# A change to a kernel

A Trainium2 kernel in Tile for eight cores. Each change is traced through the code before it is run; then its result is given, and at the end why.

## The inputs

From the reference program:

~~~python
D_MODEL = 1024
BATCH = 1
SEQ = 512
DEPTH = 1
N_HEADS_ATTN = 8
HEAD_DIM = 64
V_DIM = 2 * HEAD_DIM
QK_WIDTH = N_HEADS_ATTN * 2 * HEAD_DIM
ATTN_WIDTH = N_HEADS_ATTN * V_DIM
Q_BLOCK = 128
N_BUCKETS = 32
MAX_DISTANCE = 128
CONV_WIDTH = D_MODEL
CONV_K = 3
IN_SPLITS = (QK_WIDTH, 2 * QK_WIDTH, 2 * QK_WIDTH + ATTN_WIDTH,
             2 * QK_WIDTH + ATTN_WIDTH + CONV_WIDTH,
             2 * QK_WIDTH + ATTN_WIDTH + 2 * CONV_WIDTH,
             2 * QK_WIDTH + ATTN_WIDTH + 3 * CONV_WIDTH,
             2 * QK_WIDTH + ATTN_WIDTH + 3 * CONV_WIDTH + D_MODEL)
IN_COLS = 2 * QK_WIDTH + ATTN_WIDTH + 3 * CONV_WIDTH + 2 * D_MODEL
N_GROUPS = 4
EXPERTS_PER_GROUP = 8
N_EXPERTS = N_GROUPS * EXPERTS_PER_GROUP
TOP_K_IN_GROUP = 2
D_EXPERT = 512
EXPERT_BLOCK = 128
LN_EPS = 1e-5
DN_ALPHA = (2 * DEPTH) ** 0.25
DN_BETA = (8 * DEPTH) ** -0.25
kernel_name = "hybrid_diffattn_shortconv_hmoe_deepnorm"
_drawn_inputs = setup_float32
def setup_float32(seed: int = 0) -> dict:
    key = jax.random.key(0)
    ks = jax.random.split(key, 24)
    def nrm(k, shape, scale):
        return jax.random.normal(k, shape, jnp.float32) * scale
    L, D = DEPTH, D_MODEL
    return {
        "x": nrm(ks[0], (BATCH, SEQ, D), 1.0),
        "ln0_g": 1.0 + nrm(ks[1], (D,), 0.02),
        "ln0_b": nrm(ks[2], (D,), 0.02),
        "rel_table": nrm(ks[3], (N_BUCKETS, N_HEADS_ATTN), 0.5),
        "w_in": nrm(ks[4], (L, D, IN_COLS), D ** -0.5),
        "gate_b": nrm(ks[5], (L, 2, D), 0.1),
        "lam_vecs": nrm(ks[6], (L, 4, HEAD_DIM), 0.1),
        "subln_g": 1.0 + nrm(ks[7], (L, V_DIM), 0.02),
        "w_attn_proj": nrm(ks[8], (L, ATTN_WIDTH, D), ATTN_WIDTH ** -0.5),
        "conv_w": nrm(ks[9], (L, CONV_K, CONV_WIDTH), CONV_K ** -0.5),
        "w_conv_proj": nrm(ks[10], (L, CONV_WIDTH, D), CONV_WIDTH ** -0.5),
        "w_out": nrm(ks[11], (L, D, D), D ** -0.5 * DN_BETA),
        "ln1_g": 1.0 + nrm(ks[12], (L, D), 0.02),
        "ln1_b": nrm(ks[13], (L, D), 0.02),
        "w_rg": nrm(ks[14], (L, D, N_GROUPS), D ** -0.5),
        "b_rg": nrm(ks[15], (L, N_GROUPS), 0.01),
        "w_re": nrm(ks[16], (L, D, N_EXPERTS), D ** -0.5),
        "b_re": nrm(ks[17], (L, N_EXPERTS), 0.01),
        "w1": nrm(ks[18], (L, N_EXPERTS, D, D_EXPERT), D ** -0.5),
        "w3": nrm(ks[19], (L, N_EXPERTS, D, D_EXPERT), D ** -0.5),
        "w2": nrm(ks[20], (L, N_EXPERTS, D_EXPERT, D), D_EXPERT ** -0.5 * DN_BETA),
        "ln2_g": 1.0 + nrm(ks[21], (L, D), 0.02),
        "ln2_b": nrm(ks[22], (L, D), 0.02),
    }
def setup_float32(seed=0):
    import zlib
    import numpy as np
    out = dict(_drawn_inputs(seed))
    spreads = {}
    factors = {'gate_b': 3.258,
     'subln_g': 8.0,
     'b_rg': 192.974,
     'b_re': 21.298,
     'ln2_g': 20.432,
     'ln2_b': 21.196}
    for name, (base, spread) in spreads.items():
        noise = np.random.default_rng([zlib.crc32(name.encode()), seed]).standard_normal(out[name].shape)
        drawn = base * np.exp(spread * noise) if base else spread * noise
        out[name] = __import__('jax').numpy.asarray(drawn.astype(out[name].dtype))
    for name, factor in factors.items():
        out[name] = (out[name] * factor).astype(out[name].dtype)
    return out
def setup_inputs():
    return {k: jnp.asarray(v).astype(jnp.bfloat16) for k, v in setup_float32(0).items()}
~~~

## The kernel

This version passes the check below. Parts that the changes do not touch are left out, as marked.

~~~python
import numpy as np
import ml_dtypes
import concourse.bass as bass
from concourse import mybir
BF = mybir.dt.bfloat16
F32 = mybir.dt.float32
ALU = mybir.AluOpType
AF = mybir.ActivationFunctionType
AX = mybir.AxisListType
ALPHA = 2.0 ** 0.25
EPS = 1e-5
GROUPS = [list(range(8))]
def input_shard_spec():
    return {"rel_table": (None, ("core_a", "core_b", "hbm")), "x": (None, ("core_a", "core_b", "hbm"), None)}
def _bucket_onehot():
    oh = np.zeros((33, 640), np.float32)
    for u in range(640):
        rel = 511 - u
        if rel < 0:
            oh[32, u] = 1.0
            continue
        if rel < 16:
            b = rel
        else:
            v = np.float32(np.log(np.float32(rel) / np.float32(16))) / np.float32(np.log(8.0)) * np.float32(16)
            b = min(16 + int(v), 31)
        oh[b, u] = 1.0
    return oh
def _constants():
    cb = np.zeros((128, 512), np.float32)
    cb[:, 0:128] = np.eye(128)
    cb[:, 128:256] = np.eye(128)[::-1]
    cb[:, 256:384] = np.triu(np.ones((128, 128)), 1)
    cb[:, 384:512] = 1.0
    cf = np.zeros((128, 128 * 3 + 16), np.float32)
    cf[:, 0:128] = np.eye(128)
    i = np.arange(128)
    cf[:, 128:256] = (i[:, None] + 64) % 128 == i[None, :]
    cf[:, 256:384] = ALPHA * np.eye(128)
    cf[:, 384:400] = np.tile(np.arange(4) * 128.0 + 1.0, 4)[None, :]
    return cb.astype(ml_dtypes.bfloat16), cf
def kernel(tc, ins, outs):
    nc = tc.nc
# ... lines 44 to 56 left out
    vec_d = nc.dram_tensor("k_vec", [1, 640], BF)
    with tc.sbuf_pool(name="w", bufs=1) as wp, tc.sbuf_pool(name="s", bufs=1) as sp, \
            tc.sbuf_pool(name="r", bufs=3) as rp, tc.psum_pool(name="ps", bufs=1) as pp, \
            tc.manual_schedule(engines={mybir.EngineType.PE, mybir.EngineType.Activation, mybir.EngineType.DVE, mybir.EngineType.Pool}):
        PTAGS = [("S", 3), ("pj", 2), ("S", 3), ("pj", 2), ("S", 3), ("o", 1)]
        pctr = [0]
        def ps_tag(tag, bufs, shape=(128, 512), dt=F32):
            return pp.tile(list(shape), dt, name="p" + tag, tag=tag, bufs=bufs)
        def mm_ps():
            tag, n = PTAGS[pctr[0] % 6]
            pctr[0] += 1
            return ps_tag(tag, n)
        def s_ps():
            return ps_tag("S", 3)
        def pj_ps():
            return ps_tag("pj", 2)
        def tp_ps(shape, dt=BF):
            return pp.tile(list(shape), dt, name="tp", tag="tp", bufs=2)
        bulk = []
        def bulk_dma(out, in_, depth=2):
            d = nc.sync.dma_start(out=out, in_=in_)
            if len(bulk) >= depth:
                tc.add_manual_dep(d.ins, bulk[-depth].ins.name, mybir.DependencyInfo(mybir.DependencyClass.Sync, mybir.DependencyReason.DATA), reason="bulk throttle")
            bulk.append(d)
            return d
        mhalf = sp.tile([128, 1], F32, name="mhalf")
        nc.gpsimd.memset(mhalf[:], -0.5)
        x64 = sp.tile([64, 1024], BF, name="x64", tag="B8")
        nc.sync.dma_start(out=x64[:], in_=x[0, :, :])
        rowsA = sp.tile([16, 128], BF, name="rowsA")
        for k, nm in enumerate(["ln0_g", "ln0_b"]):
            nc.scalar.dma_start(out=rowsA[k * 8:(k + 1) * 8, :], in_=ins[nm][:].rearrange("(c p) -> c p", p=128))
        cb = sp.tile([128, 512], BF, name="cb")
        nc.scalar.dma_start(out=cb[:], in_=cb_d[:, :])
        ident = cb[:, 0:128]
        jrev = cb[:, 128:256]
        tri = cb[:, 256:384]
        ones = cb[:, 384:512]
        tab = sp.tile([33, 1], BF, name="tab")
        nc.vector.memset(tab[32:33, :], -1e30)
        nc.scalar.dma_start(out=tab[0:32, :], in_=ins["rel_table"][:, :])
        oh = sp.tile([33, 640], BF, name="oh", tag="oh")
        nc.scalar.dma_start(out=oh[:], in_=oh_d[:, :])
        rows = sp.tile([64, 128], BF, name="rows")
        nc.vector.memset(rows[:], 0.0)
        warm = sp.tile([128, 1], F32, name="warm")
        nc.scalar.activation(out=warm[:], in_=mhalf[:], func=AF.Exp)
        win = wp.tile([128, 8, 8, 128], BF, name="win", tag="win")
        def win_dma(sidx, depth=3):
            return bulk_dma(win[:, sidx, :, :],
                            w_in[0, :, bass.ds(pid * 128 + sidx * 1024, 128)].rearrange("(c p) n -> p c n", p=128), depth=depth)
        for sidx in (1, 0, 2):
            win_dma(sidx)
        xo = sp.tile([128, 512], BF, name="xo")
        for h in range(2):
            nc.sync.dma_start(out=xo[h * 64:(h + 1) * 64, :], in_=x[0, :, h * 512:(h + 1) * 512])
        cf = sp.tile([128, 400], F32, name="cf")
        nc.gpsimd.dma_start(out=cf[:], in_=cf_d[:, :])
        vrows = sp.tile([4, 512], BF, name="vrows")
# ... lines 116 to 118 left out
        vsel = sp.tile([8, 4, 128], BF, name="vsel")
        nc.gpsimd.dma_start(out=vsel[:], in_=vs_d[:, :, :])
        lamv = sp.tile([128, 4, 64], BF, name="lamv")
        nc.gpsimd.dma_start(out=lamv[:], in_=ins["lam_vecs"][0, :, :].partition_broadcast(128))
        def rsqrt(dst, var, eps):
            n = var.shape[0]
            tmp = rp.tile([128, 1], F32, name="rs_tmp")
            nc.vector.tensor_scalar(out=tmp[:n], in0=var, scalar1=eps, scalar2=None, op0=ALU.add)
            return nc.gpsimd.tensor_tensor(out=dst, in0=tmp[:n], in1=mhalf[:n], op=ALU.pow)
        wrb = sp.tile([128, 8, 36], BF, name="wrb")
        brow = sp.tile([1, 36], BF, name="brow")
        vrows2 = sp.tile([8, 512], BF, name="vrows2")
        def warm_pe(n):
            ps = pj_ps()
            for _ in range(n):
                nc.tensor.matmul(ps[:], lhsT=ident, rhs=cb[:], start=True, stop=True)
        st0 = sp.tile([64, 2, 6], F32, name="st0")
        for h in range(2):
            nc.vector.bn_stats(out=st0[:, h, :], in_=x64[:, h * 512:(h + 1) * 512])
        mv0 = sp.tile([64, 2], F32, name="mv0")
        nc.vector.bn_aggr(out=mv0[:], in_=st0[:])
        rs00 = sp.tile([64, 1], F32, name="rs00")
        pow0 = rsqrt(rs00[:], mv0[:, 1:2], EPS)
        parA = sp.tile([128, 16], F32, name="parA")
        prowA = tp_ps([128, 16])
        nc.tensor.transpose(prowA[:], rowsA[:], ident[:16, :16])
        nc.scalar.copy(out=parA[:], in_=prowA[:])
        n64 = sp.tile([64, 1024], BF, name="n64", tag="C8")
        hown = sp.tile([128, 8, 64], BF, name="hown")
        hT = sp.tile([128, 8, 512], BF, name="hT", tag="A8")
        with tc.collective(replica_groups=GROUPS, shared_outs=[hT[:]], sems=2) as cc:
# ... lines 150 to 152 left out
            for h in range(2):
                tpn = tp_ps([128, 4, 64])
                for k in range(4):
                    nc.tensor.transpose(tpn[:, k, :], n64[:, (h * 4 + k) * 128:(h * 4 + k + 1) * 128], ident[:64, :64])
                for k in range(4):
                    c = h * 4 + k
                    if h == 0:
                        nc.scalar.activation(out=hown[:, c, :], in_=tpn[:, k, :], func=AF.Identity, scale=parA[:, c:c + 1], bias=parA[:, 8 + c:9 + c])
                    else:
                        lastev = nc.vector.tensor_scalar(out=hown[:, c, :], in0=tpn[:, k, :], scalar1=parA[:, c:c + 1], scalar2=parA[:, 8 + c:9 + c], op0=ALU.mult, op1=ALU.add)
                incs.append(cc.remote_dma_broadcast_einops(hT[:, h * 4:(h + 1) * 4, :].rearrange("p c (r t) -> p c r t", r=8), hown[:, h * 4:(h + 1) * 4, :], remote_sem=cc.sems[h], repeat="R p c t -> S p c R t"))
            vps = s_ps()
            vps2 = s_ps()
            nc.tensor.matmul(vps[0:1, :], lhsT=tab[:, :], rhs=oh[:, 0:512], start=True, stop=True)
            nc.tensor.matmul(vps2[0:1, 0:128], lhsT=tab[:, :], rhs=oh[:, 512:640], start=True, stop=True)
            vec = sp.tile([1, 640], BF, name="vec")
            nc.vector.tensor_copy(vec[:, 0:512], vps[0:1, :])
            vcp = nc.vector.tensor_copy(vec[:, 512:640], vps2[0:1, 0:128])
            nc.gpsimd.dma_start(out=vec_d[:, :], in_=vec[:])
            for k, nm in enumerate(["ln1_g", "ln1_b"]):
                nc.gpsimd.dma_start(out=rows[16 + k * 8:24 + k * 8, :], in_=ins[nm][0, :].rearrange("(c p) -> c p", p=128))
            nc.gpsimd.dma_start(out=rows[32:33, :], in_=ins["subln_g"][0:1, :])
            hank = sp.tile([128, 512], BF, name="hank")
# ... lines 176 to 187 left out
        for i, sidx in enumerate((4, 5, 3, 6, 7)):
            d = win_dma(sidx)
            if i == 0:
                tc.add_manual_dep(d.ins, vcp.ins.name, mybir.DependencyInfo(mybir.DependencyClass.Sync, mybir.DependencyReason.DATA), reason="bulk after gather")
        identf = cf[:, 0:128]
        swap = cf[:, 128:256]
        alphai = cf[:, 256:384]
        gofs = cf[:, 384:400]
        iota1t = sp.tile([128, 512], F32, name="iota1t")
        iota1 = iota1t[:]
        def big(nm, key, tag):
            t = wp.tile([128, 8, 1024], BF, name=nm, tag=tag)
            for k in range(4):
                bulk_dma(t[:, 2 * k:2 * k + 2, :], ins[key][0, k * 256:(k + 1) * 256, :].rearrange("(c p) n -> p c n", p=128))
            return t
        wcp = big("wcp", "w_conv_proj", "wcp")
        wap = big("wap", "w_attn_proj", "wap")
        wot = big("wot", "w_out", "wot")
        w13 = []
        w2s = []
        for e in range(4):
            a = wp.tile([128, 2, 8, 512], BF, name=f"w13_{e}", tag=("w13a", "w13b", "wap", "win")[e])
            if e % 2 == 0:
                w2t = wp.tile([128, 2, 4, 1024], BF, name=f"w2_{e}", tag=("w2a", "wcp")[e // 2])
            b = w2t[:, e % 2, :, :]
            for k in range(2):
                for q in range(2):
                    bulk_dma(a[:, k, 4 * q:4 * q + 4, :], ins["w1" if k == 0 else "w3"][0, bass.ds(pid + e * 8, 1), q * 512:(q + 1) * 512, :].rearrange("e (c p) n -> p (e c) n", p=128))
            for q in range(2):
                bulk_dma(b[:, 2 * q:2 * q + 2, :], ins["w2"][0, bass.ds(pid + e * 8, 1), q * 256:(q + 1) * 256, :].rearrange("e (c p) n -> p (e c) n", p=128))
            w13.append(a)
            w2s.append(b)
        def vec_ps(k, alloc=None):
            ps = (alloc or mm_ps)()
            if k < 2:
                nc.tensor.matmul(ps[:], lhsT=vsel[0:4, k, :], rhs=vrows[:], start=True, stop=True)
            else:
                nc.tensor.matmul(ps[:], lhsT=vsel[0:8, k - 2, :], rhs=vrows2[:], start=True, stop=True)
            return ps
        def proj(sidx):
            ps = pj_ps()
            for c in range(8):
                nc.tensor.matmul(ps[:], lhsT=win[:, sidx, c, :], rhs=hT[:, c, :], start=(c == 0), stop=(c == 7))
            return ps
        snd1 = sp.tile([128, 8, 3, 64], BF, name="snd1", tag="G4")
        snd2 = sp.tile([128, 8, 64], BF, name="snd2")
        rcv1 = sp.tile([128, 8, 3, 64], BF, name="rcv1", tag="P4")
        rcv2 = sp.tile([128, 8, 64], BF, name="rcv2")
        qT = sp.tile([128, 512], BF, name="qT")
        kT = sp.tile([128, 512], BF, name="kT")
        v = sp.tile([128, 4, 128], BF, name="v")
        A = {}
        def at_scores(i):
            n = (i + 1) * 128
            es, lsum = [], []
            for hh in range(2):
                sps = s_ps()
                nc.tensor.matmul(sps[:, :n], lhsT=jrev, rhs=hank[:, (3 - i) * 128:512], start=True, stop=False)
                nc.tensor.matmul(sps[:, :n], lhsT=qT[hh * 64:(hh + 1) * 64, i * 128:(i + 1) * 128], rhs=kT[hh * 64:(hh + 1) * 64, :n], start=False, stop=True)
                nm = rp.tile([128, 1], F32, name=f"nm{hh}")
                nc.vector.tensor_reduce(out=nm[:], in_=sps[:, :n], axis=AX.X, op=ALU.max, negate=True)
                e = rp.tile([128, 512], BF, name=f"e{hh}", bufs=2)
                l = rp.tile([128, 1], F32, name=f"l{hh}")
# ... lines 251 to 254 left out
        def at_mix(i):
            n = (i + 1) * 128
            es, lsum = A[i]
            r2 = rp.tile([128, 1], F32, name="r2")
            nc.vector.reciprocal(r2[:], lsum[1][:])
            co = rp.tile([128, 1], F32, name="co")
            nc.vector.scalar_tensor_tensor(out=co[:], in0=lsum[0][:], scalar=nlam[:], in1=r2[:], op0=ALU.mult, op1=ALU.mult)
            a = rp.tile([128, 512], BF, name="a", bufs=2)
            nc.vector.scalar_tensor_tensor(out=a[:, :n], in0=es[1][:, :n], scalar=co[:], in1=es[0][:, :n], op0=ALU.mult, op1=ALU.add)
            l2e = rp.tile([128, 1], F32, name="l2e")
            nc.vector.tensor_scalar(out=l2e[:], in0=lsum[0][:], scalar1=lsum[0][:], scalar2=EPS, op0=ALU.mult, op1=ALU.mult)
            A[i] = (a, l2e)
        def at_tr(i):
            n = (i + 1) * 128
            a, l2e = A[i]
            tp = tp_ps([128, 512])
            for j in range(i + 1):
                nc.tensor.transpose(tp[:, j * 128:(j + 1) * 128], a[:, j * 128:(j + 1) * 128], ident)
            aT = rp.tile([128, 512], BF, name="aT", bufs=2)
            nc.scalar.copy(out=aT[:, :n], in_=tp[:, :n])
            A[i] = (aT, l2e)
        def at_av(i):
# ... lines 277 to 280 left out
            sq = rp.tile([128, 128], F32, name="sq")
            ss = rp.tile([128, 1], F32, name="ss")
            nc.scalar.activation(out=sq[:], in_=ops[:, :128], func=AF.Square, accum_out=ss[:])
            ms = rp.tile([128, 1], F32, name="ms")
            nc.vector.scalar_tensor_tensor(out=ms[:], in0=ss[:], scalar=1.0 / 128, in1=l2e[:], op0=ALU.mult, op1=ALU.add)
            rr = rp.tile([128, 1], F32, name="rr")
            nc.gpsimd.tensor_tensor(out=rr[:], in0=ms[:], in1=mhalf[:], op=ALU.pow)
            A[i] = (ops, rr)
        def at_on(i):
            ops, rr = A[i]
            on = rp.tile([128, 128], BF, name="on")
            nc.scalar.activation(out=on[:], in_=ops[:, :128], func=AF.Copy, scale=rr[:])
            A[i] = on
        def at_out(i):
            tpo = tp_ps([128, 128])
            nc.tensor.transpose(tpo[:], A[i][:], ident)
            nc.vector.tensor_scalar(out=snd2[:, 2 * i:2 * i + 2, :], in0=tpo[:].rearrange("p (s t) -> p s t", s=2), scalar1=sg8[:], scalar2=None, op0=ALU.mult)
        def ln_stats(srcs, name):
            m = len(srcs)
            st = rp.tile([128, 2, m, 6], F32, name=name + "st")
# ... lines 301 to 305 left out
            mv = sp.tile([128, 2], F32, name=name + "mv")
            nc.vector.bn_aggr(out=mv[:], in_=st[:].rearrange("p a m s -> p (a m) s"))
            rs = sp.tile([128, 1], F32, name=name + "rs")
            rsqrt(rs[:], mv[:, 1:2], EPS)
            return mv, rs
        lp = sp.tile([128, 2, 64], F32, name="lp")
        lv = lamv[:].rearrange("p (a b) d -> p a b d", b=2)
        nc.vector.tensor_tensor(out=lp[:], in0=lv[:, :, 0, :], in1=lv[:, :, 1, :], op=ALU.mult)
        ls = sp.tile([128, 2], F32, name="ls")
        nc.vector.tensor_reduce(out=ls[:], in_=lp[:], axis=AX.X, op=ALU.add)
        le = sp.tile([128, 2], F32, name="le")
        nc.scalar.activation(out=le[:], in_=ls[:], func=AF.Exp)
        nlam = sp.tile([128, 1], F32, name="nlam")
        nc.vector.tensor_tensor(out=nlam[:], in0=le[:, 1:2], in1=le[:, 0:1], op=ALU.subtract)
        nc.vector.tensor_scalar(out=nlam[:], in0=nlam[:], scalar1=-0.2, scalar2=None, op0=ALU.add)
        st2 = sp.tile([64, 2], F32, name="st2")
# ... lines 322 to 328 left out
        st2b = sp.tile([128, 2], F32, name="st2b")
        nc.vector.tensor_copy(st2b[:], rps[:, 0:2])
        res0 = sp.tile([128, 512], F32, name="res0")
# ... lines 332 to 338 left out
        par = sp.tile([128, 64], F32, name="par")
        nc.vector.tensor_copy(par[:], prow[:])
        g1c, b1c = (par[:, k * 8:(k + 1) * 8] for k in range(2, 4))
        sg8 = sp.tile([128, 1], F32, name="sg8")
        nc.vector.tensor_scalar(out=sg8[:], in0=par[:, 32:33], scalar1=0.8, scalar2=None, op0=ALU.mult)
        hgb = sp.tile([128, 2], F32, name="hgb")
        nc.vector.tensor_scalar(out=hgb[:], in0=par[:, 33:35], scalar1=0.5, scalar2=None, op0=ALU.mult)
        cw = par[:, 35:38]
        nc.gpsimd.iota(iota1, pattern=[[1, 512]], base=1, channel_multiplier=0, allow_small_or_imprecise_dtypes=True)
# ... lines 348 to 351 left out
        def gate(k):
            psg = proj(6 + k)
            th = rp.tile([128, 512], F32, name="th", tag="th", bufs=2)
            nc.scalar.activation(out=th[:], in_=psg[:], func=AF.Tanh, scale=0.5, bias=hgb[:, k:k + 1])
            nc.vector.tensor_scalar(out=snd1[:, :, k, :], in0=th[:].rearrange("p (s t) -> p s t", s=8), scalar1=0.5, scalar2=0.5, op0=ALU.mult, op1=ALU.add)
# ... lines 357 to 364 left out
        ccs = sp.tile([128, 512], F32, name="ccs", tag="F1")
        nc.scalar.copy(out=ccs[:], in_=pscc[:])
        at_mix(2)
        b1f = sp.tile([128, 2, 8, 64], BF, name="b1f", tag="P4")
        nc.gpsimd.tensor_copy(b1f[:, 0, :, :], b1c[:].unsqueeze(2).to_broadcast([128, 8, 64]))
        nc.gpsimd.tensor_copy(b1f[:, 1, :, :], g1c[:].unsqueeze(2).to_broadcast([128, 8, 64]))
        wrg = sp.tile([128, 8, 36], F32, name="wrg", tag="oh")
# ... lines 372 to 375 left out
        u = sp.tile([128, 514], F32, name="u", tag="F4")
# ... lines 377 to 382 left out
        for c in range(8):
            nc.tensor.matmul(cps[:64, 0:36], lhsT=b1f[:, 0, c, :], rhs=wrb[:, c, :], start=(c == 0), stop=False)
        nc.tensor.matmul(cps[:64, 0:36], lhsT=ones[0:1, 0:64], rhs=brow[:], start=False, stop=True)
        for c in range(8):
            nc.tensor.matmul(cps[:64, 64:100], lhsT=b1f[:, 1, c, :], rhs=wrb[:, c, :], start=(c == 0), stop=(c == 7))
        rconst = sp.tile([64, 36], F32, name="rconst")
        nc.vector.tensor_copy(rconst[:], cps[:64, 0:36])
        ncs = sp.tile([64, 36], F32, name="ncs")
        nc.vector.tensor_scalar(out=ncs[:], in0=cps[:64, 64:100], scalar1=-1.0, scalar2=None, op0=ALU.mult)
        at_on(3)
        at_scores(0)
        pscb = proj(3)
        t1 = sp.tile([128, 512], F32, name="t1", tag="F2")
        nc.scalar.activation(out=t1[:], in_=u[:, 2:514], func=AF.Copy, scale=cw[:, 2:3])
        at_mix(0)
        at_av(2)
# ... lines 399 to 401 left out
        t2 = sp.tile([128, 512], F32, name="t2", tag="F3")
        nc.vector.scalar_tensor_tensor(out=t2[:], in0=u[:, 1:513], scalar=cw[:, 1:2], in1=t1[:], op0=ALU.mult, op1=ALU.add)
        t3 = sp.tile([128, 512], F32, name="t3", tag="F1")
        nc.vector.scalar_tensor_tensor(out=t3[:], in0=u[:, 0:512], scalar=cw[:, 0:1], in1=t2[:], op0=ALU.mult, op1=ALU.add)
        nc.vector.tensor_tensor(out=snd1[:, :, 2, :], in0=t3[:].rearrange("p (s t) -> p s t", s=8), in1=pscb[:].rearrange("p (s t) -> p s t", s=8), op=ALU.mult)
        gate(0)
# ... lines 408 to 411 left out
        gate(1)
        with tc.collective(replica_groups=GROUPS, shared_outs=[rcv1[:], rcv2[:]], sems=2) as cc:
            s1, s2 = cc.sems
            at_out(1)
# ... lines 416 to 421 left out
            cc.wait_inc(s2, i2, acquire=[rcv2[:]])
        psy = mm_ps()
        for j in range(8):
            for r in range(8):
                nc.tensor.matmul(psy[:, j * 64:(j + 1) * 64], lhsT=wcp[:, r, j * 128:(j + 1) * 128], rhs=rcv1[:, r, 2, :], start=(r == 0), stop=(r == 7))
        ym = rp.tile([128, 8, 64], F32, name="ym", tag="th", bufs=2)
        nc.vector.tensor_tensor(out=ym[:], in0=psy[:].rearrange("p (j t) -> p j t", j=8), in1=rcv1[:, :, 1, :], op=ALU.mult)
        om = rp.tile([128, 8, 64], F32, name="om", tag="slu", bufs=2)
        mT = sp.tile([128, 8, 64], BF, name="mT")
        for q in range(2):
            pso = mm_ps()
            for j in range(4):
                for r in range(8):
                    nc.tensor.matmul(pso[:, j * 64:(j + 1) * 64], lhsT=wap[:, r, (4 * q + j) * 128:(4 * q + j + 1) * 128], rhs=rcv2[:, r, :], start=(r == 0), stop=(r == 7))
            nc.vector.tensor_tensor(out=om[:, 4 * q:4 * q + 4, :], in0=pso[:, 0:256].rearrange("p (j t) -> p j t", j=4), in1=rcv1[:, 4 * q:4 * q + 4, 0, :], op=ALU.mult)
            nc.vector.tensor_tensor(out=mT[:, 4 * q:4 * q + 4, :], in0=om[:, 4 * q:4 * q + 4, :], in1=ym[:, 4 * q:4 * q + 4, :], op=ALU.add)
        psm = mm_ps()
        for r in range(8):
            for h in range(2):
                nc.tensor.matmul(psm[h * 64:(h + 1) * 64, :], lhsT=mT[:, r, :], rhs=wot[:, r, h * 512:(h + 1) * 512], start=(r == 0), stop=(r == 7))
        tln = sp.tile([128, 512], F32, name="tln", tag="F1")
        nc.vector.tensor_tensor(out=tln[:], in0=psm[:], in1=res0[:], op=ALU.add)
        tpf = mm_ps()
        for c in range(4):
            nc.tensor.transpose(tpf[:, c * 128:(c + 1) * 128], tln[:, c * 128:(c + 1) * 128], identf)
        n1T = sp.tile([128, 4, 2, 64], F32, name="n1T", tag="F2")
        nc.scalar.copy(out=n1T[:], in_=tpf[:].rearrange("p (c h t) -> p c h t", c=4, h=2))
        mm1, rs1 = ln_stats([tln[:]], "l1")
        lgp = mm_ps()
        for k in range(8):
            h, c = k // 4, k % 4
            nc.tensor.matmul(lgp[:64, 0:36], lhsT=n1T[:, c, h, :], rhs=wrg[:, k, :], start=(k == 0), stop=(k == 7))
        n1b = sp.tile([128, 512], BF, name="n1b")
        nc.vector.tensor_scalar(out=n1b[:], in0=tln[:], scalar1=mm1[:, 0:1], scalar2=rs1[:], op0=ALU.subtract, op1=ALU.mult)
        H = sp.tile([128, 4, 1024], BF, name="H", tag="A8")
        Wl = sp.tile([128, 4, 4], F32, name="Wl")
        wsd = sp.tile([64, 8, 4], F32, name="wsd")
        with tc.collective(replica_groups=GROUPS, shared_outs=[H[:], Wl[:]], sems=2) as cc:
# ... lines 460 to 463 left out
            lg = sp.tile([64, 36], F32, name="lg")
            nc.vector.scalar_tensor_tensor(out=lg[:], in0=ncs[:], scalar=mm1[:64, 0:1], in1=lgp[:64, 0:36], op0=ALU.mult, op1=ALU.add)
            nc.vector.scalar_tensor_tensor(out=lg[:], in0=lg[:], scalar=rs1[:64], in1=rconst[:], op0=ALU.mult, op1=ALU.add)
            ngm = sp.tile([64, 1], F32, name="ngm")
            nc.vector.tensor_reduce(out=ngm[:], in_=lg[:, 0:4], axis=AX.X, op=ALU.max, negate=True)
            eg = sp.tile([64, 4], F32, name="eg")
            gsum = sp.tile([64, 1], F32, name="gsum")
            nc.scalar.activation(out=eg[:], in_=lg[:, 0:4], func=AF.Exp, bias=ngm[:], accum_out=gsum[:])
            pen = sp.tile([64, 4], F32, name="pen")
            nc.vector.tensor_scalar(out=pen[:], in0=lg[:, 0:4], scalar1=ngm[:], scalar2=0.0, op0=ALU.add, op1=ALU.is_lt)
            em = sp.tile([64, 4, 8], F32, name="em")
            nc.vector.scalar_tensor_tensor(out=em[:], in0=pen[:].unsqueeze(2).to_broadcast([64, 4, 8]), scalar=-1e30, in1=lg[:, 4:36].rearrange("p (g s) -> p g s", g=4), op0=ALU.mult, op1=ALU.add)
            m8 = sp.tile([64, 8], F32, name="m8")
            nc.vector.max(out=m8[:], in_=em[:].rearrange("p g s -> p (g s)"))
            nm1 = sp.tile([64, 1], F32, name="nm1")
            nc.vector.tensor_scalar(out=nm1[:], in0=m8[:, 0:1], scalar1=-1.0, scalar2=None, op0=ALU.mult)
            ee = sp.tile([64, 4, 8], F32, name="ee")
            nc.scalar.activation(out=ee[:], in_=em[:], func=AF.Exp, bias=nm1[:])
            wu = sp.tile([64, 4, 8], F32, name="wu")
            ssum = sp.tile([64, 1], F32, name="ssum")
            nc.vector.scalar_tensor_tensor(out=wu[:], in0=em[:], scalar=m8[:, 1:2], in1=ee[:], op0=ALU.is_ge, op1=ALU.mult, accum_out=ssum[:])
            pr = sp.tile([64, 1], F32, name="pr")
            nc.vector.tensor_tensor(out=pr[:], in0=gsum[:], in1=ssum[:], op=ALU.mult)
            nc.vector.reciprocal(pr[:], pr[:])
            nc.vector.tensor_scalar(out=wsd[:], in0=wu[:].rearrange("p g s -> p s g"), scalar1=pr[:], scalar2=None, op0=ALU.mult)
            warm_pe(12)
            i2 = cc.remote_dma_broadcast_einops(Wl[:], wsd[:], remote_sem=s2, rearrange="R (a b) S c -> S (R a) b c", sizes={"a": 16, "b": 4})
            cc.wait_inc(s2, i2, acquire=[Wl[:]])
            cc.wait_inc(s1, i1, acquire=[H[:]])
        I = sp.tile([128, 28], BF, name="I")
        nc.gpsimd.memset(I[:, 0:12], 0.0)
        nc.vector.tensor_scalar(out=I[:, 12:28], in0=Wl[:].rearrange("p b g -> p (b g)"), scalar1=0.0, scalar2=None, op0=ALU.is_gt)
        pos = mm_ps()
        I2 = I[:, 12:28]
        nc.tensor.matmul(pos[:, 0:16], lhsT=tri, rhs=I2, start=True, stop=False)
        for s in range(1, 4):
            nc.tensor.matmul(pos[:, 0:16], lhsT=ones, rhs=I[:, 12 - 4 * s:28 - 4 * s], start=False, stop=(s == 3))
        sl = sp.tile([128, 16], F32, name="sl")
        nc.vector.tensor_tensor(out=sl[:], in0=pos[:, 0:16], in1=gofs, op=ALU.add)
        nc.vector.tensor_tensor(out=sl[:], in0=sl[:], in1=I2, op=ALU.mult)
        slot = sp.tile([128, 4], F32, name="slot")
        nc.vector.tensor_reduce(out=slot[:], in_=sl[:].rearrange("p (b g) -> p b g", g=4), axis=AX.X, op=ALU.add)
        wsum = sp.tile([128, 4], F32, name="wsum")
        nc.vector.tensor_reduce(out=wsum[:], in_=Wl[:], axis=AX.X, op=ALU.add)
        wsb = sp.tile([128, 4], BF, name="wsb")
        nc.vector.tensor_copy(wsb[:], wsum[:])
        P = sp.tile([128, 4, 512], BF, name="P", tag="P4")
        for b in range(4):
            nc.vector.tensor_scalar(out=P[:, b, :], in0=iota1, scalar1=slot[:, b:b + 1], scalar2=None, op0=ALU.is_equal)
        XT = sp.tile([128, 8, 512], BF, name="XT", tag="B8")
        for c in range(8):
            ps = mm_ps()
            for b in range(4):
                nc.tensor.matmul(ps[:], lhsT=H[:, b, c * 128:(c + 1) * 128], rhs=P[:, b, :], start=(b == 0), stop=(b == 3))
            if c % 2 == 0:
                nc.scalar.activation(out=XT[:, c, :], in_=ps[:], func=AF.Identity, scale=g1c[:, c:c + 1], bias=b1c[:, c:c + 1])
            else:
                nc.vector.tensor_scalar(out=XT[:, c, :], in0=ps[:], scalar1=g1c[:, c:c + 1], scalar2=b1c[:, c:c + 1], op0=ALU.mult, op1=ALU.add)
        gps = mm_ps()
        for e in range(4):
            for b in range(4):
                nc.tensor.matmul(gps[:, e:e + 1], lhsT=P[:, b, e * 128:(e + 1) * 128], rhs=wsb[:, b:b + 1], start=(b == 0), stop=(b == 3))
        gs = sp.tile([128, 4], F32, name="gs")
        nc.vector.tensor_copy(gs[:], gps[:, 0:4])
        GT = sp.tile([128, 4, 512], BF, name="GT", tag="G4")
        for e in range(4):
            tp = tp_ps([128, 512])
            for b in range(4):
                nc.tensor.transpose(tp[:, b * 128:(b + 1) * 128], P[:, b, e * 128:(e + 1) * 128], ident)
            nc.vector.tensor_copy(GT[:, e, :], tp[:])
        res1 = sp.tile([128, 512], F32, name="res1")
        nc.vector.scalar_tensor_tensor(out=res1[:], in0=tln[:], scalar=mm1[:, 0:1], in1=vec_ps(2)[:], op0=ALU.subtract, op1=ALU.mult)
        nc.vector.scalar_tensor_tensor(out=res1[:], in0=res1[:], scalar=rs1[:], in1=vec_ps(3)[:], op0=ALU.mult, op1=ALU.add)
        g2s = sp.tile([128, 512], F32, name="g2s", tag="F3")
        nc.scalar.copy(out=g2s[:], in_=vec_ps(4)[:])
        b2s = sp.tile([128, 512], F32, name="b2s", tag="F2")
        nc.scalar.copy(out=b2s[:], in_=vec_ps(5)[:])
        Y = sp.tile([128, 4, 1024], BF, name="Y", tag="C8")
        hids = []
        def up(e):
            p1 = mm_ps()
            p3 = mm_ps()
            for j in range(4):
                for c in range(8):
                    nc.tensor.matmul(p1[:, j * 128:(j + 1) * 128], lhsT=w13[e][:, 0, c, j * 128:(j + 1) * 128], rhs=XT[:, c, e * 128:(e + 1) * 128], start=(c == 0), stop=(c == 7))
            for j in range(4):
                for c in range(8):
                    nc.tensor.matmul(p3[:, j * 128:(j + 1) * 128], lhsT=w13[e][:, 1, c, j * 128:(j + 1) * 128], rhs=XT[:, c, e * 128:(e + 1) * 128], start=(c == 0), stop=(c == 7))
            th = rp.tile([128, 512], F32, name="th", tag="th", bufs=2)
            nc.scalar.activation(out=th[:], in_=p1[:], func=AF.Tanh, scale=0.5)
            sl_ = rp.tile([128, 512], F32, name="slu", tag="slu", bufs=2)
            nc.vector.scalar_tensor_tensor(out=sl_[:], in0=th[:], scalar=1.0, in1=p1[:], op0=ALU.add, op1=ALU.mult)
            hid = rp.tile([128, 512], BF, name="hid", bufs=2)
            nc.vector.scalar_tensor_tensor(out=hid[:], in0=sl_[:], scalar=0.5, in1=p3[:], op0=ALU.mult, op1=ALU.mult)
            hids.append(hid)
        def down(e):
            hid = hids[e]
            for h in range(2):
                py = mm_ps()
                for j in range(4):
                    nc.tensor.matmul(py[:], lhsT=hid[:, j * 128:(j + 1) * 128], rhs=w2s[e][:, j, h * 512:(h + 1) * 512], start=(j == 0), stop=(j == 3))
                if h == 0:
                    nc.scalar.mul(Y[:, e, h * 512:(h + 1) * 512], py[:], gs[:, e:e + 1])
                else:
                    nc.vector.tensor_scalar(out=Y[:, e, h * 512:(h + 1) * 512], in0=py[:], scalar1=gs[:, e:e + 1], scalar2=None, op0=ALU.mult)
        part = wp.tile([128, 2, 4, 512], BF, name="part", tag="wot")
        snd3 = sp.tile([128, 2, 4, 512], BF, name="snd3", tag="A8")
        rcv3 = sp.tile([128, 8, 512], BF, name="rcv3", tag="B8")
        up(0)
        up(1)
        down(0)
        up(2)
        down(1)
        down(2)
        for h in range(2):
            for b in range(4):
                ps = mm_ps()
                for e in range(3):
                    nc.tensor.matmul(ps[:], lhsT=GT[:, e, b * 128:(b + 1) * 128], rhs=Y[:, e, h * 512:(h + 1) * 512], start=(e == 0), stop=(e == 2))
                if b % 2 == 0:
                    nc.scalar.copy(out=part[:, h, b, :], in_=ps[:])
                else:
                    nc.vector.tensor_copy(part[:, h, b, :], ps[:])
        up(3)
        down(3)
        with tc.collective(replica_groups=GROUPS, shared_outs=[rcv3[:]], sems=2) as cc:
            incs = [0, 0]
            for k in range(2):
                cols = slice(k * 256, (k + 1) * 256)
                for h in range(2):
                    for q in range(2):
                        ps = mm_ps()
                        for b in range(2):
                            o = ps[:, b * 256:(b + 1) * 256]
                            nc.tensor.matmul(o, lhsT=ident, rhs=part[:, h, 2 * q + b, cols], start=True, stop=False)
                            nc.tensor.matmul(o, lhsT=GT[:, 3, (2 * q + b) * 128:(2 * q + b + 1) * 128], rhs=Y[:, 3, h * 512 + k * 256:h * 512 + (k + 1) * 256], start=False, stop=True)
                        src = ps[:].rearrange("p (b c) -> p b c", b=2)
                        if q == 0:
                            nc.scalar.copy(out=snd3[:, h, 0:2, cols], in_=src)
                        else:
                            nc.vector.tensor_copy(snd3[:, h, 2:4, cols], src)
                    incs[k] += cc.remote_dma_broadcast_einops(rcv3[h * 64:(h + 1) * 64, :, cols], snd3[:, h, :, cols], remote_sem=cc.sems[k], rearrange="R (S a) b c -> S (a b) R c", sizes={"a": 16, "b": 4})
            psf = [mm_ps() for k in range(2)]
            for k in range(2):
                nc.tensor.matmul(psf[k][:, 0:256], lhsT=alphai, rhs=res1[:, k * 256:(k + 1) * 256], start=True, stop=False)
            for k in range(2):
                cols = slice(k * 256, (k + 1) * 256)
                cc.wait_inc(cc.sems[k], incs[k], acquire=[rcv3[:, :, cols]])
                for r in range(8):
                    nc.tensor.matmul(psf[k][:, 0:256], lhsT=ident, rhs=rcv3[:, r, cols], start=False, stop=(r == 7))
        mm2, rs2 = ln_stats([psf[0][:, 0:256], psf[1][:, 0:256]], "l2")
        t2n = sp.tile([128, 512], F32, name="t2n", tag="F4")
        fo = sp.tile([128, 512], BF, name="fo")
        fin = sp.tile([128, 8, 512], BF, name="fin", tag="C8")
        for k in range(2):
            cols = slice(k * 256, (k + 1) * 256)
            nc.vector.scalar_tensor_tensor(out=t2n[:, cols], in0=psf[k][:, 0:256], scalar=mm2[:, 0:1], in1=g2s[:, cols], op0=ALU.subtract, op1=ALU.mult)
        with tc.collective(replica_groups=GROUPS, shared_outs=[fin[:]], sems=2) as cc:
            incs = []
            for k in range(2):
                cols = slice(k * 256, (k + 1) * 256)
                nc.vector.scalar_tensor_tensor(out=fo[:, cols], in0=t2n[:, cols], scalar=rs2[:], in1=b2s[:, cols], op0=ALU.mult, op1=ALU.add)
                incs.append(cc.remote_dma_broadcast_einops(fin[:, :, cols], fo[:, cols], remote_sem=cc.sems[k], repeat="R p c -> S p R c"))
            for k in range(2):
                cols = slice(k * 256, (k + 1) * 256)
                cc.wait_inc(cc.sems[k], incs[k], acquire=[fin[:, :, cols]])
        for k in range(2):
            for h in range(2):
                eng = nc.sync if h == 0 else nc.scalar
                eng.dma_start(out=out[0, :, h * 512 + k * 256:h * 512 + (k + 1) * 256].rearrange("(r t) c -> t r c", r=8), in_=fin[h * 64:(h + 1) * 64, :, k * 256:(k + 1) * 256])
~~~

## The check

Each version is built for the chip and then run in the instruction-level simulator with its race detector on. The run must end, and the outputs must be finite and agree with the reference within bounds. A version can fail by a data race, a semaphore race, a deadlock, NaN or inf, wrong values, a read of memory that it has not written, or a refusal by the build. The simulator fills memory that was never written with NaN and refuses most reads of bytes that still belong to an earlier tile. Tile gives a tile its slot at its first write; tiles of one tag take their slots in the order in which the code first writes them, while other ready work may be reordered; a deadlock over slots is found when the kernel is built.

## Change 1, to the kernel above

~~~diff
--- before.py
+++ after.py
@@ -4,6 +4,7 @@
 from concourse import mybir
 BF = mybir.dt.bfloat16
 F32 = mybir.dt.float32
+I32 = mybir.dt.int32
 ALU = mybir.AluOpType
 AF = mybir.ActivationFunctionType
 AX = mybir.AxisListType
@@ -129,9 +130,8 @@
         brow = sp.tile([1, 36], BF, name="brow")
         vrows2 = sp.tile([8, 512], BF, name="vrows2")
         def warm_pe(n):
-            ps = pj_ps()
             for _ in range(n):
-                nc.tensor.matmul(ps[:], lhsT=ident, rhs=cb[:], start=True, stop=True)
+                nc.tensor.matmul(mm_ps()[:], lhsT=ident, rhs=cb[:], start=True, stop=True)
         st0 = sp.tile([64, 2, 6], F32, name="st0")
         for h in range(2):
             nc.vector.bn_stats(out=st0[:, h, :], in_=x64[:, h * 512:(h + 1) * 512])
@@ -498,39 +498,73 @@
         nc.tensor.matmul(pos[:, 0:16], lhsT=tri, rhs=I2, start=True, stop=False)
         for s in range(1, 4):
             nc.tensor.matmul(pos[:, 0:16], lhsT=ones, rhs=I[:, 12 - 4 * s:28 - 4 * s], start=False, stop=(s == 3))
-        sl = sp.tile([128, 16], F32, name="sl")
-        nc.vector.tensor_tensor(out=sl[:], in0=pos[:, 0:16], in1=gofs, op=ALU.add)
-        nc.vector.tensor_tensor(out=sl[:], in0=sl[:], in1=I2, op=ALU.mult)
+        cnt = mm_ps()
+        for b in range(4):
+            nc.tensor.matmul(cnt[:, 0:4], lhsT=ones, rhs=I[:, 12 + 4 * b:16 + 4 * b], start=(b == 0), stop=(b == 3))
+        cnti = sp.tile([128, 4], I32, name="cnti")
+        nc.vector.tensor_scalar(out=cnti[:], in0=cnt[:, 0:4], scalar1=1.0, scalar2=128.0, op0=ALU.max, op1=ALU.min)
+        cmax = sp.tile([128, 1], F32, name="cmax")
+        over = sp.tile([128, 1], I32, name="over")
+        P = sp.tile([128, 4, 512], BF, name="P", tag="P4")
+        XT = sp.tile([128, 8, 512], BF, name="XT", tag="B8")
+        GT = sp.tile([128, 4, 512], BF, name="GT", tag="G4")
+        gs = sp.tile([128, 4], F32, name="gs")
+        q = sp.tile([128, 16], F32, name="q")
+        va = sp.tile([128, 16], F32, name="va")
         slot = sp.tile([128, 4], F32, name="slot")
-        nc.vector.tensor_reduce(out=slot[:], in_=sl[:].rearrange("p (b g) -> p b g", g=4), axis=AX.X, op=ALU.add)
         wsum = sp.tile([128, 4], F32, name="wsum")
+        wsb = sp.tile([128, 4], BF, name="wsb")
+        shp = [nc.tensor.shape_register(e) for e in range(4)]
+        def slots(o):
+            if o == 0:
+                nc.vector.scalar_tensor_tensor(out=va[:], in0=pos[:, 0:16], scalar=128.0, in1=I2, op0=ALU.is_lt, op1=ALU.mult)
+                nc.vector.tensor_copy(q[:], pos[:, 0:16])
+            else:
+                nc.vector.tensor_scalar(out=q[:], in0=q[:], scalar1=-128.0, scalar2=None, op0=ALU.add)
+                nc.vector.scalar_tensor_tensor(out=va[:], in0=q[:], scalar=0.0, in1=I2, op0=ALU.is_ge, op1=ALU.mult)
+                nc.vector.scalar_tensor_tensor(out=va[:], in0=q[:], scalar=128.0, in1=va[:], op0=ALU.is_lt, op1=ALU.mult)
+            sl = rp.tile([128, 16], F32, name="sl")
+            nc.vector.tensor_tensor(out=sl[:], in0=q[:], in1=gofs, op=ALU.add)
+            nc.vector.tensor_tensor(out=sl[:], in0=sl[:], in1=va[:], op=ALU.mult)
+            nc.vector.tensor_reduce(out=slot[:], in_=sl[:].rearrange("p (b g) -> p b g", g=4), axis=AX.X, op=ALU.add)
+            for b in range(4):
+                nc.vector.tensor_scalar(out=P[:, b, :], in0=iota1, scalar1=slot[:, b:b + 1], scalar2=None, op0=ALU.is_equal)
+        def gather(dyn):
+            for c in range(8):
+                ps = mm_ps()
+                if dyn:
+                    for e in range(4):
+                        for b in range(4):
+                            nc.tensor.matmul(ps[:, e * 128:(e + 1) * 128].shape_from_register(shp[e]), lhsT=H[:, b, c * 128:(c + 1) * 128],
+                                             rhs=P[:, b, e * 128:(e + 1) * 128].shape_from_register(shp[e]), start=(b == 0), stop=(b == 3))
+                else:
+                    for b in range(4):
+                        nc.tensor.matmul(ps[:], lhsT=H[:, b, c * 128:(c + 1) * 128], rhs=P[:, b, :], start=(b == 0), stop=(b == 3))
+                if c % 2 == 0:
+                    nc.scalar.activation(out=XT[:, c, :], in_=ps[:], func=AF.Identity, scale=g1c[:, c:c + 1], bias=b1c[:, c:c + 1])
+                else:
+                    nc.vector.tensor_scalar(out=XT[:, c, :], in0=ps[:], scalar1=g1c[:, c:c + 1], scalar2=b1c[:, c:c + 1], op0=ALU.mult, op1=ALU.add)
+        def gates_and_transposes():
+            gps = mm_ps()
+            for e in range(4):
+                for b in range(4):
+                    nc.tensor.matmul(gps[:, e:e + 1], lhsT=P[:, b, e * 128:(e + 1) * 128], rhs=wsb[:, b:b + 1], start=(b == 0), stop=(b == 3))
+            nc.vector.tensor_copy(gs[:], gps[:, 0:4])
+            for e in range(4):
+                tp = tp_ps([128, 512])
+                for b in range(4):
+                    nc.tensor.transpose(tp[:, b * 128:(b + 1) * 128], P[:, b, e * 128:(e + 1) * 128], ident)
+                nc.vector.tensor_copy(GT[:, e, :], tp[:])
+        slots(0)
+        for e in range(4):
+            ne = nc.values_load(cnti[0:1, e:e + 1], engines=[mybir.EngineType.PE], min_val=1, max_val=128, skip_runtime_bounds_check_because="clamped to 1..128 by the tensor_scalar that wrote it")
+            nc.tensor.move_shape([shp[e]], [[(1, ne)]])
         nc.vector.tensor_reduce(out=wsum[:], in_=Wl[:], axis=AX.X, op=ALU.add)
-        wsb = sp.tile([128, 4], BF, name="wsb")
         nc.vector.tensor_copy(wsb[:], wsum[:])
-        P = sp.tile([128, 4, 512], BF, name="P", tag="P4")
-        for b in range(4):
-            nc.vector.tensor_scalar(out=P[:, b, :], in0=iota1, scalar1=slot[:, b:b + 1], scalar2=None, op0=ALU.is_equal)
-        XT = sp.tile([128, 8, 512], BF, name="XT", tag="B8")
-        for c in range(8):
-            ps = mm_ps()
-            for b in range(4):
-                nc.tensor.matmul(ps[:], lhsT=H[:, b, c * 128:(c + 1) * 128], rhs=P[:, b, :], start=(b == 0), stop=(b == 3))
-            if c % 2 == 0:
-                nc.scalar.activation(out=XT[:, c, :], in_=ps[:], func=AF.Identity, scale=g1c[:, c:c + 1], bias=b1c[:, c:c + 1])
-            else:
-                nc.vector.tensor_scalar(out=XT[:, c, :], in0=ps[:], scalar1=g1c[:, c:c + 1], scalar2=b1c[:, c:c + 1], op0=ALU.mult, op1=ALU.add)
-        gps = mm_ps()
-        for e in range(4):
-            for b in range(4):
-                nc.tensor.matmul(gps[:, e:e + 1], lhsT=P[:, b, e * 128:(e + 1) * 128], rhs=wsb[:, b:b + 1], start=(b == 0), stop=(b == 3))
-        gs = sp.tile([128, 4], F32, name="gs")
-        nc.vector.tensor_copy(gs[:], gps[:, 0:4])
-        GT = sp.tile([128, 4, 512], BF, name="GT", tag="G4")
-        for e in range(4):
-            tp = tp_ps([128, 512])
-            for b in range(4):
-                nc.tensor.transpose(tp[:, b * 128:(b + 1) * 128], P[:, b, e * 128:(e + 1) * 128], ident)
-            nc.vector.tensor_copy(GT[:, e, :], tp[:])
+        nc.vector.tensor_reduce(out=cmax[:], in_=cnt[:, 0:4], axis=AX.X, op=ALU.max)
+        nc.vector.tensor_scalar(out=over[:], in0=cmax[:], scalar1=128.0, scalar2=None, op0=ALU.is_gt)
+        gather(True)
+        gates_and_transposes()
         res1 = sp.tile([128, 512], F32, name="res1")
         nc.vector.scalar_tensor_tensor(out=res1[:], in0=tln[:], scalar=mm1[:, 0:1], in1=vec_ps(2)[:], op0=ALU.subtract, op1=ALU.mult)
         nc.vector.scalar_tensor_tensor(out=res1[:], in0=res1[:], scalar=rs1[:], in1=vec_ps(3)[:], op0=ALU.mult, op1=ALU.add)
@@ -539,23 +573,24 @@
         b2s = sp.tile([128, 512], F32, name="b2s", tag="F2")
         nc.scalar.copy(out=b2s[:], in_=vec_ps(5)[:])
         Y = sp.tile([128, 4, 1024], BF, name="Y", tag="C8")
-        hids = []
-        def up(e):
+        hids = {}
+        def up(e, dyn=True):
             p1 = mm_ps()
             p3 = mm_ps()
-            for j in range(4):
-                for c in range(8):
-                    nc.tensor.matmul(p1[:, j * 128:(j + 1) * 128], lhsT=w13[e][:, 0, c, j * 128:(j + 1) * 128], rhs=XT[:, c, e * 128:(e + 1) * 128], start=(c == 0), stop=(c == 7))
-            for j in range(4):
-                for c in range(8):
-                    nc.tensor.matmul(p3[:, j * 128:(j + 1) * 128], lhsT=w13[e][:, 1, c, j * 128:(j + 1) * 128], rhs=XT[:, c, e * 128:(e + 1) * 128], start=(c == 0), stop=(c == 7))
+            for k, p in enumerate((p1, p3)):
+                for j in range(4):
+                    o = p[:, j * 128:(j + 1) * 128]
+                    for c in range(8):
+                        r = XT[:, c, e * 128:(e + 1) * 128]
+                        nc.tensor.matmul(o.shape_from_register(shp[e]) if dyn else o, lhsT=w13[e][:, k, c, j * 128:(j + 1) * 128],
+                                         rhs=r.shape_from_register(shp[e]) if dyn else r, start=(c == 0), stop=(c == 7))
             th = rp.tile([128, 512], F32, name="th", tag="th", bufs=2)
             nc.scalar.activation(out=th[:], in_=p1[:], func=AF.Tanh, scale=0.5)
             sl_ = rp.tile([128, 512], F32, name="slu", tag="slu", bufs=2)
             nc.vector.scalar_tensor_tensor(out=sl_[:], in0=th[:], scalar=1.0, in1=p1[:], op0=ALU.add, op1=ALU.mult)
             hid = rp.tile([128, 512], BF, name="hid", bufs=2)
             nc.vector.scalar_tensor_tensor(out=hid[:], in0=sl_[:], scalar=0.5, in1=p3[:], op0=ALU.mult, op1=ALU.mult)
-            hids.append(hid)
+            hids[e] = hid
         def down(e):
             hid = hids[e]
             for h in range(2):
@@ -586,6 +621,25 @@
                     nc.vector.tensor_copy(part[:, h, b, :], ps[:])
         up(3)
         down(3)
+        def scatter_add(es):
+            for h in range(2):
+                for b in range(4):
+                    ps = mm_ps()
+                    for i, e in enumerate(es):
+                        nc.tensor.matmul(ps[:], lhsT=GT[:, e, b * 128:(b + 1) * 128], rhs=Y[:, e, h * 512:(h + 1) * 512], start=(i == 0), stop=(i == len(es) - 1))
+                    nc.vector.tensor_tensor(out=part[:, h, b, :], in0=ps[:], in1=part[:, h, b, :], op=ALU.add)
+        ovr = nc.values_load(over[0:1, 0:1], engines=[mybir.EngineType.PE, mybir.EngineType.Activation, mybir.EngineType.DVE], min_val=0, max_val=1, skip_runtime_bounds_check_because="result of a comparison")
+        with tc.If(ovr > 0):
+            scatter_add([3])
+            for o in range(1, 4):
+                slots(o)
+                gather(False)
+                gates_and_transposes()
+                for e in range(4):
+                    up(e, False)
+                    down(e)
+                scatter_add(range(4))
+            nc.vector.memset(Y[:, 3, :], 0.0)
         with tc.collective(replica_groups=GROUPS, shared_outs=[rcv3[:]], sems=2) as cc:
             incs = [0, 0]
             for k in range(2):
~~~

### Trace

1. Hunks in order.
   - The name `I32` is added.
   - `warm_pe` takes a fresh `mm_ps()` tile per matmul (tags S, pj, o) instead of one `pj_ps()`.
   - The slot code gains `cnt` (PSUM), `cnti` and `over` (int32), `cmax`, `q`, `va`, and four PE shape registers. `slots`, `gather` and `gates_and_transposes` become functions. `P`, `XT`, `GT` and `gs` keep their tags P4, B8, G4 and none.
   - The first gather uses register-held column counts.
   - `up` gains `dyn`, and `hids` becomes a dict.
   - After `down(3)` come `scatter_add`, `ovr` and a `tc.If` body. The body ends in a memset of `Y[:, 3, :]`.

2. `warm_pe(12)` in the routing collective. `PTAGS` has period 6: S, pj, S, pj, S, o. Twelve calls make two full cycles, so S gets six tiles over 3 slots, pj four over 2, and o two over 1. Each matmul writes `rhs=cb[:]`, 512 fp32 columns, which is one whole bank. Every one of the six banks therefore ends holding constants 0 or 1, whatever the phase of `pctr`. Is a live tile in the way? `lgp` is live until the first `lg` op, which DVE issues earlier and which needs nothing from these matmuls. PE waits and proceeds. Other calls of `warm_pe` lie in left-out lines and are not judged.

3. `cnt` and `cnti`. For b = 0..3 the rhs is `I[:, 12+4b:16+4b]`, so the slices are 12:16, 16:20, 20:24, 24:28, inside 28 columns. `ones` sums over 128 partitions, so every partition of `cnt` holds the four expert counts. `cnti` is max 1, min 128, written as int32 to SBUF from a single PSUM input, which VectorE may read. Is it written before PE loads it? `nc.values_load(cnti[0:1, e:e + 1]` follows its writer, and Tile tracks that dependency. `cmax` reads `cnt` after the loads in code order, and needs no later PE work, so the `cnt` slot is freed.

4. `slots(0)`. `va` = (pos < 128) × I2, with one PSUM input and one SBUF input. `q` copies `pos`. `sl = (q + gofs) * va` gives g·128 + 1 + rank, the old value for ranks below 128. `iota1` starts at 1, so rank 0 of group 0 hits column 0. For o = 1, `q` drops by 128, and the window is 0 ≤ q < 128. For o = 3, q is the rank minus 384, which covers 512 tokens. The name `q` is rebound by `for q in range(2):` only in the later collective, after the last call of `slots`. Closed.

5. The `If` body. `scatter_add([3])` adds expert 3's first chunk, and each later round adds all four experts. The final memset makes the last `GT[:, 3]` × `Y[:, 3]` product zero. `ps` is the only PSUM input of the add into `part`. The body's instructions sit on PE, ACT and DVE, exactly the three engines named for `ovr`. `H` (A8) is still read there, and `snd3` of the same tag is first written after the block. `rcv3` (B8) likewise follows the last read of `XT`. The arithmetic agrees.

6. `gather(True)`, c = 0. `ps = mm_ps()` is a new tile over a 512-column bank. For e = 0..3 the matmul writes `ps[:, e * 128:(e + 1) * 128].shape_from_register(shp[e])`, where the register is set by `move_shape([shp[e]], [[(1, ne)]])`. So columns e·128 .. e·128+ne−1 are written. With ne = 40, columns 40..127 of that block are untouched by any of the sixteen matmuls.

   Next comes `nc.scalar.activation(out=XT[:, c, :], in_=ps[:]` over all 512 columns. What fills the gap? No memset of `ps` stands before it, and the static form that wrote the whole tile is now only in the `else` branch. The bytes are those of an earlier tile of the tag: from `warm_pe`, or at later c from an earlier trip's tile.

7. Can ne be 128 for every expert, which would close the gap? There are 512 tokens with two experts each, hence 1024 assignments over 32 experts, a mean of 32. Each core holds one expert per group. All 32 counts at 128 would need 4096 assignments. So nearly every block on the cores leaves columns unwritten, regardless of schedule.

8. Would the stale columns harm the values? They are finite: 0 or 1 after step 2, later products of finite data. `XT` stays finite there. In `up`, `p1` and `p3` have the same gap, and `th`, `sl_` and `hid` read them full width. Such a slot's gate is a sum over zero columns of `P`, so `gs` is 0 and `Y` is 0 for it. The −1e30 mask left by the scores in S banks was overwritten by step 2's full-width matmuls. So numerically the unused slots vanish, and NaN or wrong values do not follow.

9. Does the check accept the read itself? It refuses most reads of bytes that still belong to an earlier tile. The warm tiles are separate `mm_ps()` tiles, so their writes do not make the columns belong to the gather's `ps`. By the stated rule the read at c = 0 is of another tile's bytes. One reservation stands: if ownership is recorded from the static 128-column access pattern, not the executed count, the read would be admitted. No printed line decides that.

10. Accumulation bits. The first matmul of each e has start, which clears the bank's bits over its quadrants. The Trainium skill's PSUM page says only bits are cleared, not data, and bytes not written keep their old contents. Expert e = 0 has finished its four matmuls before e = 1 starts, so no open group loses a sum. The page also confirms that the gap columns hold old data.

11. PSUM sharing between engines: each reader of `ps` follows the matmuls through Tile's tracking, and the next user of the bank waits for release. `psf` takes two consecutive tags, never o twice. Nothing is found here.

12. Weighing. The numeric design holds: stale columns are finite and gated to zero, and the overflow path is consistent. The certain oddity is the full-width read of `ps` in `gather(True)`, after writes of only ne columns per block. It occurs on the first trip on any schedule and is repeated in `up`. Under the stated rule the forecast is a refused read of another tile's bytes. The chief doubt is whether the register-shaped write counts as covering its static width.

Verdict before the run: it reads memory that it has not written, or goes out of bounds (chance of passing: 36 in 100).

### Result

The version read memory that it had not written, or went out of bounds.

~~~text
concourse.bass_interp.WorkerFailure: Worker process crashed during simulation: 2 (exit code 1), 4 (exit code 1), 5 (exit code 1), 6 (exit code 1), 7 (exit code 1), 8 (exit code 1)
Worker 2 raised RuntimeError: Attempt to read data for psum tensor pS_965 (id: 70) accessed memory that's potentially conflicting with
- pS_890 (line 65, id: 64)
(The other workers' errors are in this exception's `raised`, and on stderr.)
~~~

## Trying a fix

Step 6 found it: `pS_965` (id 70) is an S tile read full width after register-shaped writes, and `pS_890` (id 64) is the earlier tile owning the gap. Step 12 names the same slip in `up`. Both places need the whole bank written first.

~~~diff
--- before.py
+++ after.py
@@ -534,4 +534,5 @@
                 ps = mm_ps()
                 if dyn:
+                    nc.vector.memset(ps[:], 0.0)
                     for e in range(4):
                         for b in range(4):
@@ -579,4 +580,6 @@
             p3 = mm_ps()
             for k, p in enumerate((p1, p3)):
+                if dyn:
+                    nc.vector.memset(p[:], 0.0)
                 for j in range(4):
                     o = p[:, j * 128:(j + 1) * 128]
~~~

Each memset writes all 512 columns of its tile, and the matmuls with `start` then overwrite only their ne columns, so every full-width read finds the tile's own zeros or sums. No space is added, and code order keeps the slot waits free of a cycle. The order between VectorE and the register-shaped matmuls rests on Tile's tracking. The `tc.If` body and the shape registers may still hide a second fault. Chance of passing: 77 in 100.

The patched version passed the check.

The run confirms that full-width zeros give the reads in `gather(True)` and `up` bytes of their own tile; the patched version was not run on a chip. The patch removes the read that the check refused: the gap columns now hold the tile's own zeros instead of stale bytes. By step 8's argument the unused slots are gated to zero either way, so the patch is not shown to change any output on a chip. Neither hunk was run alone, so the need for the one in `up` is not proven. The printed code shows no further place to mend.

## Why change 1 failed

The rule comes from the check's text: most reads may not touch bytes that still belong to an earlier tile, even if those bytes hold harmless values. Before the change the static matmuls protected these lines: `rhs=P[:, b, :]` wrote all 512 columns, and in `up` four blocks of 128 filled each tile.

On a chip the failing version would likely give the right result: the warm matmuls fill all six banks with finite values, the PSUM page says unwritten bytes keep old data, and unused slots get gate 0. Only the checker objects.

The trace in hindsight. Steps 6 and 9 decided it, by the real cause. The result settles step 9's reservation: the static width did not count as covering, and the read was refused. The pass of the patched version agrees. The message names no instruction, so it does not tell whether `pS_965` is a tile of `gather(True)` or of `up`; the reads in `gather(True)` come first in code order, and both have the same gap. Step 6 is loose about the later trips: if the six banks are taken in turn, c = 1 to 3 still meet banks of the warm tiles, c = 4 and 5 those of `pos` and `cnt`, and only c = 6 and 7 that of an earlier trip.

Step 2's counts recompute: 12 calls give S six, pj four, o two. Step 3's slices and step 7's 1024 assignments, mean 32, and 4096 also hold. Step 7's "nearly every block" goes further than its count: at most 8 of the 32 blocks can be full (1024 / 128), so at least 24 leave a gap.

Step 8's claim of finite stale data rests on the warm fill. In the patched version the gap columns start as zeros, so it no longer matters there. The failing run stopped before its result could bear on steps 4 and 5. The pass shows that the version builds and agrees with the reference, but no printed line tells whether any core entered the overflow arm.

To carry over. When a matmul's column count moves into a register, compare the columns it really writes with the columns the next engine reads, and ask whether every column that is read was written before in the same tile, not merely in the same bank.
